# A change to a kernel

A Trainium2 kernel in Tile for eight cores. Each change is traced through the code before it is run; then its result is given, and at the end why.

## The inputs

From the reference program:

~~~python
D_MODEL = 1024
BATCH = 1
SEQ = 256
DEPTH = 2
GRID_W = 64
CTX_LEN = 256
EPS = 1e-6
CONV_CH = 512
CONV_WIDTH = 31
N_HEADS = 8
HEAD_DIM = 64
V_DIM = 2 * HEAD_DIM
QK_W = N_HEADS * 2 * HEAD_DIM
ATTN_W = N_HEADS * V_DIM
Q_BLOCK = 128
ROPE_BASE = 10000.0
POOL_CH = 512
POOL_WINDOWS = (2, 4, 8, 16)
POOL_GROUP = POOL_CH // len(POOL_WINDOWS)
N_BRANCH = 3
D_FF = -(-(8 * D_MODEL) // (3 * 256)) * 256
N_MOD = 6
COL_A = 0
COL_Q = COL_A + 2 * CONV_CH
COL_K = COL_Q + QK_W
COL_V = COL_K + QK_W
COL_P = COL_V + ATTN_W
COL_G = COL_P + POOL_CH
IN_W = COL_G + N_BRANCH * D_MODEL
kernel_name = "hybrid_conv_diffattn_pool_dit_block"
~~~

The reference program's inputs, by name, type and shape, before any split over the cores:

~~~text
x: bfloat16 [1, 256, 1024]
c: bfloat16 [1, 1024]
ctx: bfloat16 [1, 256, 1024]
c_ctx: bfloat16 [1024]
w_mod: bfloat16 [2, 1024, 6144]
b_mod: bfloat16 [2, 6144]
g_pre_mix: bfloat16 [2, 1024]
g_post_mix: bfloat16 [2, 1024]
w_in: bfloat16 [2, 1024, 7680]
b_gate: bfloat16 [2, 3072]
conv_w: bfloat16 [2, 31, 512]
conv_b: bfloat16 [2, 512]
conv_ln_g: bfloat16 [2, 512]
conv_ln_b: bfloat16 [2, 512]
w_conv_out: bfloat16 [2, 512, 1024]
lam_q1: bfloat16 [2, 64]
lam_k1: bfloat16 [2, 64]
lam_q2: bfloat16 [2, 64]
lam_k2: bfloat16 [2, 64]
subln_g: bfloat16 [2, 128]
w_attn_out: bfloat16 [2, 1024, 1024]
w_pool_group: bfloat16 [2, 4, 128, 128]
pool_scale: bfloat16 [2, 512]
w_pool_out: bfloat16 [2, 512, 1024]
w_out: bfloat16 [2, 1024, 1024]
g_pre_ffn: bfloat16 [2, 1024]
g_post_ffn: bfloat16 [2, 1024]
w_ffn_in: bfloat16 [2, 1024, 5632]
w_ffn_out: bfloat16 [2, 2816, 1024]
~~~

## The kernel

This version passes the check below. Parts that the changes do not touch are left out, as marked.

~~~python
import math
import numpy as np
import concourse.bass as bass
import concourse.tile as tile
from concourse import mybir
from concourse.masks import make_identity
BF = mybir.dt.bfloat16
F16 = mybir.dt.float16
F32 = mybir.dt.float32
ACT = mybir.ActivationFunctionType
ALU = mybir.AluOpType
AX = mybir.AxisListType
# ... lines 13 to 17 left out
def _rope_tables():
# ... lines 19 to 23 left out
    for p in range(128):
# ... lines 25 to 27 left out
        sg = -1.0 if j < 16 else 1.0
# ... lines 29 to 46 left out
def kernel(tc, ins, outs):
# ... lines 48 to 54 left out
    es = ExitStack()
    with es:
        es.enter_context(tc.manual_schedule(engines={mybir.EngineType.PE, mybir.EngineType.Activation, mybir.EngineType.DVE}))
# ... lines 58 to 60 left out
        sm = es.enter_context(tc.sbuf_pool(name="sm", bufs=3))
        psp = es.enter_context(tc.psum_pool(name="psp", bufs=8))
        def ps(name, shape=(128, 512), dt=F32):
            return psp.tile(list(shape), dt, name=name, tag="ps")
        def exch(dst, src, pattern, kind, stream, sizes=None):
            with tc.collective(replica_groups=GROUPS, shared_outs=[dst], sems=1, stream=stream) as cc:
                (r,) = cc.sems
                inc = cc.remote_dma_broadcast_einops(dst, src, remote_sem=r, sizes=sizes, **{kind: pattern})
                cc.wait_inc(r, inc, acquire=[dst])
# ... lines 70 to 81 left out
        W = [dict(), dict()]
        def win(l, key, cols):
            n = sum(c[1] for c in cols)
            t = wp.tile([128, 8, n], BF, name=f"w_{key}{l}")
            o = 0
            src = ins["w_in"][l].rearrange("(k p) c -> p k c", p=128)
            for base, n_ in cols:
                ld(t[:, :, o:o + n_], src[:, :, bass.ds(pid * n_ + base, n_)])
                o += n_
            W[l][key] = t
        def wmod_a(l):
            t = wp.tile([128, 8, 256], BF, name=f"wma{l}", tag="wma", bufs=1)
            ld(t[:], ins["w_mod"][l].rearrange("(k p) c -> p k c", p=128)[:, :, bass.ds(pid * 256, 256)])
            W[l]["ma"] = t
        def wmod_b(l):
            t = act.tile([128, 8, 512], BF, name=f"wmb{l}", tag="wmb", bufs=1)
# ... lines 98 to 100 left out
            W[l]["mb"] = t
        def wrest1(l):
            t = wp.tile([128, 4, 128], BF, name=f"w_yc{l}")
            ld(t[:], ins["w_pool_out"][l].rearrange("(g p) c -> p g c", p=128)[:, :, bass.ds(pid * 128, 128)])
            W[l]["yc"] = t
            t = wp.tile([128, 4, 128], BF, name=f"w_pg{l}")
            ld(t[:], ins["w_pool_group"][l].rearrange("g c d -> c g d"))
            W[l]["pg"] = t
            t = wp.tile([128, 4, 128], BF, name=f"w_ya{l}")
            ld(t[:], ins["w_conv_out"][l].rearrange("(q j) c -> q j c", j=4)[:, :, bass.ds(pid * 128, 128)])
            W[l]["ya"] = t
            t = wp.tile([128, 8, 128], BF, name=f"w_yb{l}")
            ld(t[:], ins["w_attn_out"][l].rearrange("(k p) c -> p k c", p=128)[:, :, bass.ds(pid * 128, 128)])
            W[l]["yb"] = t
            t = wp.tile([128, 1024], BF, name=f"w_o{l}")
            ld(t[:], ins["w_out"][l])
            W[l]["o"] = t
        def wffn(l):
            t = wp.tile([128, 2, 8, 352], BF, name=f"w_fi{l}")
            src = ins["w_ffn_in"][l].rearrange("(k p) c -> p k c", p=128)
            for kh in range(2):
                for h in range(2):
                    ld(t[:, h, 4 * kh:4 * kh + 4], src[:, 4 * kh:4 * kh + 4, bass.ds(pid * 352 + 2816 * h, 352)])
            W[l]["fi"] = t
            t = wp.tile([128, 3, 1024], BF, name=f"w_fo{l}")
            ld(t[:, 0:2], ins["w_ffn_out"][l][0:256, :].rearrange("(a p) c -> p a c", p=128))
            ld(t[0:96, 2], ins["w_ffn_out"][l][256:352, :])
            W[l]["fo"] = t
        def wgate(l):
            t = wp.tile([128, 3, 8, 128], BF, name=f"w_g{l}")
            src = ins["w_in"][l].rearrange("(k p) c -> p k c", p=128)
# ... lines 132 to 146 stand in the diff
            cw = ins["conv_w"][l]
            sl(t4[16 * l:16 * l + 15, :].rearrange("j (a c) -> j a c", a=2),
# ... lines 149 to 156 stand in the diff
        win(0, "glu", [(0, 64), (512, 64)])
        band = cst.tile([128, 2, 256], F16, name="band")
        sl(band[:], band_d[bass.ds(pid, 1), :, :, :].rearrange("o p a t -> p (o a) t"))
        lamr = cst.tile([128, 4, 2, 64], BF, name="lamr")
        for i, nm in enumerate(("lam_q1", "lam_k1", "lam_q2", "lam_k2")):
            sl(lamr[:, i], ins[nm][:, :].unsqueeze(0).to_broadcast([128, 2, 64]))
        t3 = cst.tile([64, 128], BF, name="t3")
        for i, nm in enumerate(("g_post_mix", "g_pre_ffn", "g_post_ffn")):
            sl(t3[16 * i:16 * i + 16, :], ins[nm].rearrange("l (k p) -> (l k) p", p=128))
        sl(t3[48:56, :], ins["pool_scale"].rearrange("l (k p) -> (l k) p", p=128))
        sl(t3[56:58, :], ins["subln_g"][:, :])
        sl(t3[58:64, :], ins["b_gate"].rearrange("l (s c) -> (l s) c", s=3)[:, bass.ds(pid * 128, 128)])
        xown_in = {}
        for s, nm in (("x", "x"), ("c", "ctx")):
            xown_in[s] = act.tile([32, 1024], BF, name=f"xown_in_{s}", tag=f"za{s}", bufs=1)
            sl(xown_in[s][:], ins[nm][0][bass.ds(pid * 32, 32), :])
        lnp = cst.tile([128, 2, 2, 4], BF, name="lnp")
        for i, nm in enumerate(("conv_ln_g", "conv_ln_b")):
            sl(lnp[:, i], ins[nm].rearrange("l (q j) -> q l j", j=4))
# ... lines 176 to 179 left out
        wmod_a(1)
        wmod_b(1)
        win(1, "k", [(2048, 128)])
        win(1, "q", [(1024, 128)])
        win(1, "vp", [(3072, 128), (4096, 64)])
        win(1, "glu", [(0, 64), (512, 64)])
# ... lines 186 to 188 left out
        id16 = cst.tile([128, 128], F16, name="id16")
        make_identity(nc, id16[:])
        idb = cst.tile([128, 128], BF, name="idb")
        nc.vector.tensor_copy(idb[:], id16[:])
        id32 = cst.tile([128, 128], F32, name="id32")
        m2 = cst.tile([128, 64], F16, name="m2")
        perm = cst.tile([128, 128], F16, name="perm")
        def more_consts():
            nc.vector.tensor_copy(id32[:], id16[:])
            nc.vector.tensor_add(m2[:], id16[:, 0:64], id16[:, 64:128])
            pv, iv = (t[:].rearrange("p (a b c) -> p a b c", b=2, c=16) for t in (perm, id16))
            for b in range(2):
                nc.vector.tensor_copy(pv[:, :, b], iv[:, :, 1 - b])
        ones = cst.tile([128, 1], BF, name="ones")
# ... lines 203 to 207 left out
        upad = {}
        for s in "xc":
            upad[s] = cst.tile([128, 288], F16, name=f"upad_{s}")
            nc.gpsimd.memset(upad[s][:], 0.0)
        def rsqrt_cols(name, ss, n, scale, parts=128):
# ... lines 213 to 226 left out
        def mod_part(l, keys, stream):
            n = sum(W[l][key].shape[2] // 128 for key in keys)
            pt = ps(f"mod{keys[0]}{l}", (128, n, 2))
            o = 0
            offs = []
            for key in keys:
                nk_ = W[l][key].shape[2] // 128
                for j in range(nk_):
                    for k in range(8):
                        nc.tensor.matmul(pt[:, o + j], W[l][key][:, k, j * 128:(j + 1) * 128], sc[:, :, k], start=k == 0, stop=k == 7)
                offs.append((key, o, nk_))
                o += nk_
            snd = cst.tile([128, n, 2], F32, name=f"ms{keys[0]}{l}")
            nc.vector.tensor_copy(snd[:], pt[:])
            rcv = cst.tile([128, 8, n, 2], F32, name=f"mr{keys[0]}{l}")
            exch(rcv[:], snd[:], "R p j s -> S p R j s", "repeat", stream)
            for key, o_, nk_ in offs:
                modr[key, l] = rcv[:, :, o_:o_ + nk_]
# ... lines 245 to 249 left out
        bgh = cst.tile([128, 6], F32, name="bgh")
        cwT = cst.tile([128, 34], F32, name="cwT")
        lnh = cst.tile([128, 2, 2, 4], F32, name="lnh")
        lam_init = [0.8 - 0.6 * math.exp(-0.3 * l) for l in range(2)]
        nlam = cst.tile([128, 2], F32, name="nlam")
        def vec_first():
            pt = ps("bmTp", (128, 96), BF)
            nc.tensor.transpose(pt[:], t2[:], idb[0:96, 0:96])
            nc.vector.tensor_copy(bmT[:].rearrange("p l g -> p (l g)"), pt[:])
            pt = ps("vTp0", (128, 16), BF)
            nc.tensor.transpose(pt[:], t5[:], idb[0:16, 0:16])
            nc.vector.tensor_copy(vT[:, 0:16], pt[:])
        def vec_conv():
            pt = ps("cwTp", (128, 34), BF)
            nc.tensor.transpose(pt[:], t4[:], idb[0:34, 0:34])
            nc.vector.tensor_copy(cwT[:], pt[:])
        def vec_lam():
# ... lines 267 to 274 left out
            for l in range(2):
                nc.vector.tensor_scalar(out=nlam[:, l:l + 1], in0=nlam[:, l:l + 1], scalar1=-lam_init[l], scalar2=None, op0=ALU.add)
        def vec_rest():
            pt = ps("vTp", (128, 64), BF)
            nc.tensor.transpose(pt[:], t3[:], idb[0:64, 0:64])
            nc.vector.tensor_copy(vT[:, 16:80], pt[:])
            nc.vector.tensor_scalar(out=bgh[:], in0=vT[:, 74:80], scalar1=0.5, scalar2=None, op0=ALU.mult)
# ... lines 282 to 285 left out
        def own(s):
            pt = ps(f"xown_{s}", (128, 8, 32), BF)
            for k in range(8):
                nc.tensor.transpose(pt[:, k], xown_in[s][:, k * 128:(k + 1) * 128], idb[0:32, 0:32])
            xT[s] = cst.tile([128, 8, 32], F32, name=f"xT_{s}")
            nc.scalar.copy(xT[s][:], pt[:])
        D = {}
        PW = {}
        def prep_d(l):
            D[l] = wp.tile([128, 16, 64], F16, name=f"D{l}")
            nc.vector.tensor_tensor(D[l][:], m2[:].unsqueeze(1).to_broadcast([128, 16, 64]),
                                    cwT[:, 16 * l:16 * l + 16].unsqueeze(2).to_broadcast([128, 16, 64]), op=ALU.mult)
        def prep(l):
            pgT = wp.tile([128, 4, 128], BF, name=f"pgT{l}", tag="pgT", bufs=1)
            pt = ps(f"pgTp{l}", (128, 4, 128), BF)
            for g in range(4):
                nc.tensor.transpose(pt[:, g], W[l]["pg"][:, g], idb[:])
            nc.vector.tensor_copy(pgT[:], pt[:])
            ws = wp.tile([128, 4, 128], F16, name=f"wps{l}", tag="wps", bufs=1)
            nc.vector.tensor_tensor(ws[:], W[l]["yc"][:], pscale[:, l].unsqueeze(2).to_broadcast([128, 4, 128]), op=ALU.mult)
            pw = ps(f"pw{l}", (128, 4, 128))
            for g in range(4):
                gt = pgT[:, g].rearrange("p (q j) -> p j q", j=4)
                for j in range(4):
                    nc.tensor.matmul(pw[32 * g:32 * g + 32, j], gt[:, j], ws[:, g], start=True, stop=True,
                                     tile_position=(0, 32 * g))
            PW[l] = wp.tile([128, 4, 128], F16, name=f"PW{l}")
            nc.vector.tensor_copy(PW[l][:], pw[:])
        xhat = {}
        xss = {}
        def norm_a(s):
            ss = sm.tile([128, 2], F32, name=f"ss0{s}", tag="ss0")
            xss[s] = ss
            junk = act.tile([128, 1024], BF, name=f"junk{s}", tag="zn", bufs=1)
            nc.scalar.activation(junk[:], xin[s][:, 0], ACT.Square, accum_out=ss[:, 0:1])
            junk2 = act.tile([128, 1024], BF, name=f"junk2{s}", tag="zt", bufs=1)
            nc.vector.scalar_tensor_tensor(out=junk2[:], in0=xin[s][:, 1], scalar=1.0, in1=xin[s][:, 1], op0=ALU.mult, op1=ALU.mult, accum_out=ss[:, 1:2])
        def norm_b(s):
            r = rsqrt_cols(f"x0{s}", xss[s][:], 2, 1.0 / 1024)
            xhat[s] = act.tile([128, 2, 1024], F16, name=f"xhat{s}", tag=f"rs{s}", bufs=1)
# ... lines 326 to 339 stand in the diff
            nc.vector.tensor_tensor(m[:].rearrange("p (r j) s -> p r j s", j=2), modr["ma", l],
                                    bmT[:, l, 0:16].rearrange("p (r j) -> p r j", j=2).unsqueeze(3).to_broadcast([128, 8, 2, 2]), op=ALU.add)
            A = cst.tile([128, 2, 8], F32, name=f"A1_{l}")
            for i in range(2):
                nc.vector.scalar_tensor_tensor(out=A[:, i], in0=m[:, 8:16, i], scalar=1.0, in1=gain["pm"][:, l], op0=ALU.add, op1=ALU.mult)
            for i, s in enumerate("xc"):
                mod[l, s, "A1"] = A[:, i]
                mod[l, s, "B1"] = m[:, 0:8, i]
        def mod_fin_b(l):
            m = cst.tile([128, 32, 2], F32, name=f"mB{l}")
            nc.vector.tensor_tensor(m[:].rearrange("p (r j) s -> p r j s", j=4), modr["mb", l],
                                    bmT[:, l, 16:48].rearrange("p (r j) -> p r j", j=4).unsqueeze(3).to_broadcast([128, 8, 4, 2]), op=ALU.add)
            V = cst.tile([128, 2, 3, 8], F32, name=f"V{l}")
            for i, s in enumerate("xc"):
                nc.vector.tensor_tensor(V[:, i, 0], m[:, 0:8, i], gain["om"][:, l], op=ALU.mult)
                nc.vector.scalar_tensor_tensor(out=V[:, i, 1], in0=m[:, 16:24, i], scalar=1.0, in1=gain["pf"][:, l], op0=ALU.add, op1=ALU.mult)
                nc.vector.tensor_tensor(V[:, i, 2], m[:, 24:32, i], gain["of"][:, l], op=ALU.mult)
                mod[l, s, "G1"] = V[:, i, 0]
                mod[l, s, "A2"] = V[:, i, 1]
                mod[l, s, "G2"] = V[:, i, 2]
                mod[l, s, "B2"] = m[:, 8:16, i]
        hT = {}
        h0p = {}
        for s in "cx":
            hT[s] = act.tile([128, 8, 256], F16, name=f"h0{s}", tag=f"hT{s}", bufs=1)
            for k2 in range(4):
                pt = ps(f"h0p{s}{k2}", (128, 2, 256), F16)
                h0p[s, k2] = pt
                for kk in range(2):
                    k = 2 * k2 + kk
                    for t in range(2):
                        nc.tensor.transpose(pt[:, kk, t * 128:(t + 1) * 128], xhat[s][:, t, k * 128:(k + 1) * 128], id16[:])
        mod_fin_a(0)
        for s in "cx":
            for k in range(8):
                src = h0p[s, k // 2][:, k % 2]
                a_, b_ = mod[0, s, "A1"][:, k:k + 1], mod[0, s, "B1"][:, k:k + 1]
                if k % 2 == 0 and k < 6:
# ... lines 378 to 383 stand in the diff
        gt_ = {}
        CP = {}
        ZA = {}
        OG = {}
        def mm8(dst, w, h):
# ... lines 389 to 416 stand in the diff
                nc.vector.tensor_tensor(sh[:, h], p2[:], rope[:, 1, h], op=ALU.mult)
                nc.vector.tensor_add(dst, qk[:, h], sh[:, h])
        def st_q_ctx(l):
            p = ps(f"qc{l}", (128, 256))
# ... lines 421 to 447 stand in the diff
            st = ps(f"lnst{s}{l}", (128, 2, 2))
            for t in range(2):
                for j in range(4):
                    nc.tensor.matmul(st[:, 0, t:t + 1], CP[s][:, j, t * 128:(t + 1) * 128], ones16[:], start=j == 0, stop=j == 3)
# ... lines 452 to 457 stand in the diff
            nc.vector.scalar_tensor_tensor(out=mu2[:], in0=mu[:], scalar=-512.0, in1=mu[:], op0=ALU.mult, op1=ALU.mult)
            var = sm.tile([128, 2], F32, name=f"var{s}{l}", tag="var")
# ... lines 460 to 537 stand in the diff
            for b in range(4):
                p = ps(f"{nm}p{s}{l}{b}", (128, 2, 256))
                for kk in range(2):
                    mk(2 * b + kk, p[:, kk])
                if b % 2 == 0:
# ... lines 543 to 567 stand in the diff
            for k in range(8):
                nc.tensor.matmul(p, sq[:, k], ones[:], start=k == 0, stop=k == 7)
        def tok_bc(dst, r):
            nc.tensor.matmul(dst, r.to_broadcast([32, 128]), id32[0:32, 0:32], start=True, stop=True)
        def st_sx(name, s):
            sq = act.tile([128, 8, 32], BF, name=f"sqx{name}{s}", tag="sq", bufs=3)
            nc.scalar.activation(sq[:], xT[s][:], ACT.Square)
            p = ps(f"sx{name}{s}", (32, 1))
            colsum(p[:], sq)
            sx[s] = cst.tile([32, 1], F32, name=f"sx{name}{s}")
            nc.vector.tensor_copy(sx[s][:], p[:])
        def st_post(l, s, G, A, B, nm):
            y = ps(f"y{nm}{s}{l}", (128, 8, 32))
            for R in range(8):
                nc.tensor.matmul(y[:].rearrange("p k t -> p (k t)"), id16[:], RS[s][:, R].rearrange("p k t -> p (k t)"), start=R == 0, stop=R == 7)
            sq = act.tile([128, 8, 32], BF, name=f"sqy{nm}{s}{l}", tag="sq", bufs=3)
            nc.scalar.activation(sq[:], y[:], ACT.Square)
# ... lines 585 to 614 stand in the diff
            hT[s] = act.tile([128, 8, 256], F16, name=f"h{nm}{s}{l}", tag=f"hT{s}", bufs=1)
            exch(hT[s][:], snd[:], "R p k t -> S p k (R t)", "repeat", s)
            if (l, nm) != (1, "a"):
                st_sx(f"{nm}{l}", s)
        def st_ffn(l, s):
            a = act.tile([128, 3, 256], F16, name=f"fa{s}{l}", tag=f"fa{s}", bufs=1)
            for c in range(3):
                n = 128 if c < 2 else 96
                p = ps(f"f{s}{l}{c}", (128, 512))
                for h in range(2):
                    mm8(p[0:n, h * 256:(h + 1) * 256], lambda k: W[l]["fi"][:, h, k, c * 128:c * 128 + n], hT[s])
                th = act.tile([128, 256], F16, name=f"fth{s}{l}{c}", tag="fth", bufs=2)
                nc.scalar.activation(th[0:n], p[0:n, 0:256], ACT.Tanh, scale=0.5)
# ... lines 628 to 692 stand in the diff
            for k in range(4):
                nc.tensor.transpose(pt[:, k * 128:(k + 1) * 128], xT["x"][:, 4 * h + k], id32[:])
            if h == 0:
                nc.scalar.copy(snd[:, 0:512], pt[:])
            else:
                nc.vector.tensor_copy(snd[:, 512:1024], pt[:])
        fin = act.tile([128, 2, 1024], BF, name="fin", tag="hTc", bufs=1)
        exch(fin[:], snd[:], "R (t j) c -> S (R t) j c", "repeat", "x", sizes={"j": 2})
        nc.sync.dma_start(out=out[0].rearrange("(q j) c -> q j c", j=2), in_=fin[:])
~~~

## The check

Each version is built for the chip and then run in the instruction-level simulator with its race detector on. The run must end, and the outputs must be finite and agree with the reference within bounds. A version can fail by a data race, a semaphore race, a deadlock, NaN or inf, wrong values, a read of memory that it has not written, or a refusal by the build. The simulator fills memory that was never written with NaN and refuses most reads of bytes that still belong to an earlier tile. Tile gives a tile its slot at its first write; tiles of one tag take their slots in the order in which the code first writes them, while other ready work may be reordered; a deadlock over slots is found when the kernel is built.

## Change 1, to the kernel above

~~~diff
--- before.py
+++ after.py
@@ -132,15 +132,19 @@
             for i in range(3):
                 ld(t[:, i], src[:, :, bass.ds(pid * 128 + 4608 + 1024 * i, 128)])
             W[l]["g"] = t
-        wmod_a(0)
         xin = {}
-        for s, nm in (("c", "ctx"), ("x", "x")):
+        def load_x(s, nm):
             xin[s] = act.tile([128, 2, 1024], BF, name=f"xin_{s}", tag=f"rss{s}", bufs=1)
             nc.scalar.dma_start(out=xin[s][:], in_=ins[nm][0].rearrange("(t p) d -> p t d", p=128))
+        load_x("c", "ctx")
+        wmod_a(0)
+        load_x("x", "x")
+        win(0, "k", [(2048, 128)])
         t2 = cst.tile([96, 128], BF, name="t2")
         sl(t2[:], ins["b_mod"].rearrange("l (g p) -> (l g) p", p=128))
         t5 = cst.tile([16, 128], BF, name="t5")
         sl(t5[:], ins["g_pre_mix"].rearrange("l (k p) -> (l k) p", p=128))
+        win(0, "q", [(1024, 128)])
         t4 = cst.tile([34, 128], BF, name="t4")
         nc.gpsimd.memset(t4[:], 0.0)
         for l in range(2):
@@ -149,8 +153,6 @@
                cw[0:30, bass.ds(pid * 64, 64)].rearrange("(j a) c -> j a c", a=2))
             sl(t4[16 * l + 15:16 * l + 16, 0:64], cw[30:31, bass.ds(pid * 64, 64)])
         sl(t4[32:34, 0:64], ins["conv_b"][:, bass.ds(pid * 64, 64)])
-        win(0, "k", [(2048, 128)])
-        win(0, "q", [(1024, 128)])
         rope = cst.tile([128, 2, 512], F16, name="rope")
         sl(rope[:], rope_d[:, :, :])
         win(0, "vp", [(3072, 128), (4096, 64)])
@@ -326,14 +328,12 @@
             for t in range(2):
                 nc.vector.tensor_scalar(out=xhat[s][:, t], in0=xin[s][:, t], scalar1=r[:, t:t + 1], scalar2=None, op0=ALU.mult)
         norm_a("c")
+        more_consts()
+        norm_b("c")
+        norm_a("x")
         mod_part(0, ("ma",), "m")
-        norm_a("x")
-        norm_b("c")
         norm_b("x")
-        more_consts()
         vec_first()
-        vec_conv()
-        prep_d(0)
         mod = {}
         def mod_fin_a(l):
             m = cst.tile([128, 16, 2], F32, name=f"mA{l}")
@@ -378,6 +378,9 @@
                     nc.scalar.activation(hT[s][:, k], src, ACT.Identity, scale=a_, bias=b_)
                 else:
                     nc.vector.tensor_scalar(out=hT[s][:, k], in0=src, scalar1=a_, scalar2=b_, op0=ALU.mult, op1=ALU.add)
+        def run(g):
+            for _ in g:
+                pass
         kT = {}
         vp = {}
         qT = {}
@@ -389,28 +392,37 @@
             for k in range(8):
                 nc.tensor.matmul(dst, w(k), h[:, k], start=k == 0, stop=k == 7)
         def st_k_ctx(l):
-            kT[l] = act.tile([128, 512], F16, name=f"kT{l}", tag="kT", bufs=2)
-            vp[l] = act.tile([128, 4, 192], F16, name=f"vp{l}", tag="vp", bufs=2)
             p = ps(f"kc{l}", (128, 256))
             mm8(p[:], lambda k: W[l]["k"][:, k], hT["c"])
             nc.scalar.copy(kT[l][:, 0:256], p[:])
-        def st_vp(l, s):
+        def st_vp(l, s, on_act):
             off = 0 if s == "c" else 2
             n = 192 if (l == 0 or s == "x") else 128
             p = ps(f"vp{s}{l}", (128, 2, 192))
             for t in range(2):
                 for k in range(8):
                     nc.tensor.matmul(p[:, t, 0:n], hT[s][:, k, t * 128:(t + 1) * 128], W[l]["vp"][:, k, 0:n], start=k == 0, stop=k == 7)
-            nc.vector.tensor_copy(vp[l][:, off:off + 2, 0:n], p[:, :, 0:n])
-        def st_qk_x(l):
+            if on_act:
+                nc.scalar.copy(vp[l][:, off:off + 2, 0:n], p[:, :, 0:n])
+            else:
+                nc.vector.tensor_copy(vp[l][:, off:off + 2, 0:n], p[:, :, 0:n])
+        for l in range(2):
+            kT[l] = act.tile([128, 512], F16, name=f"kT{l}", tag="kT", bufs=2)
+            vp[l] = act.tile([128, 4, 192], F16, name=f"vp{l}", tag="vp", bufs=2)
+        QK = {}
+        def qk_mm(l):
             qk = act.tile([128, 512], F16, name=f"qk16{l}", tag="zq", bufs=1)
+            QK[l] = qk
+            for key, o in (("q", 0), ("k", 256)):
+                p = ps(f"{key}x{l}", (128, 256))
+                mm8(p[:], lambda k: W[l][key][:, k], hT["x"])
+                nc.scalar.copy(qk[:, o:o + 256], p[:])
+        def qk_rope(l):
+            qk = QK[l]
             sh = act.tile([128, 512], F16, name=f"qksh{l}", tag="bs", bufs=1)
             qT[l, "x"] = act.tile([128, 256], F16, name=f"qTx{l}", tag="qTx", bufs=1)
-            for key, o, dst in (("k", 256, kT[l][:, 256:512]), ("q", 0, qT[l, "x"][:])):
-                p = ps(f"{key}x{l}", (128, 256))
-                mm8(p[:], lambda k: W[l][key][:, k], hT["x"])
+            for key, o, dst in (("q", 0, qT[l, "x"][:]), ("k", 256, kT[l][:, 256:512])):
                 h = slice(o, o + 256)
-                nc.scalar.copy(qk[:, h], p[:])
                 p2 = ps(f"{key}x2{l}", (128, 256))
                 nc.tensor.matmul(p2[:], perm[:], qk[:, h], start=True, stop=True)
                 nc.vector.tensor_tensor(qk[:, h], qk[:, h], rope[:, 0, h], op=ALU.mult)
@@ -421,27 +433,34 @@
             mm8(p[:], lambda k: W[l]["q"][:, k], hT["c"])
             qT[l, "c"] = act.tile([128, 256], F16, name=f"qTc{l}", tag="qTc", bufs=1)
             nc.scalar.mul(qT[l, "c"][:], p[:], 0.125)
-        def st_conv_pool(l, s):
+        GL, CS, PO, P, E, S2 = {}, {}, {}, {}, {}, {}
+        def cv_glu(l, s):
             p = ps(f"glu{s}{l}", (128, 256))
             mm8(p[:], lambda k: W[l]["glu"][:, k], hT[s])
             th = act.tile([64, 256], F16, name=f"gth{s}{l}", tag="gth", bufs=2)
             nc.scalar.activation(th[:], p[64:128, :], ACT.Tanh, scale=0.5)
+            GL[s] = (p, th)
+        def cv_u(l, s):
+            p, th = GL[s]
             u = upad[s]
             nc.vector.scalar_tensor_tensor(out=u[0:64, 15:271], in0=th[:], scalar=1.0, in1=p[0:64, :], op0=ALU.add, op1=ALU.mult)
             nc.scalar.copy(u[64:128, 14:270], u[0:64, 15:271])
-            snd = act.tile([64, 2, 256], F16, name=f"cps{s}{l}", tag=f"cps{s}", bufs=1)
+        def cv_pool(l, s):
+            CS[s] = act.tile([64, 2, 256], F16, name=f"cps{s}{l}", tag=f"cps{s}", bufs=1)
             pp = ps(f"pool{s}{l}", (64, 256))
             off = 0 if s == "c" else 2
             for t in range(2):
                 nc.tensor.matmul(pp[:], vp[l][:, off + t, 128:192], band[:, t], start=t == 0, stop=t == 1)
-            nc.vector.tensor_copy(snd[:, 1], pp[:])
+            nc.vector.tensor_copy(CS[s][:, 1], pp[:])
+        def cv_conv(l, s):
             pc = ps(f"conv{s}{l}", (64, 256))
             for j in range(16):
-                nc.tensor.matmul(pc[:], D[l][:, j], u[:, 2 * j:2 * j + 256], start=j == 0, stop=j == 15)
-            nc.scalar.activation(snd[:, 0], pc[:], ACT.Identity, scale=0.5, bias=cwT[0:64, 32 + l:33 + l])
+                nc.tensor.matmul(pc[:], D[l][:, j], upad[s][:, 2 * j:2 * j + 256], start=j == 0, stop=j == 15)
+            nc.scalar.activation(CS[s][:, 0], pc[:], ACT.Identity, scale=0.5, bias=cwT[0:64, 32 + l:33 + l])
             CP[s] = act.tile([128, 4, 512], F16, name=f"cpr{s}{l}", tag=f"cpr{s}", bufs=1)
-            exch(CP[s][:], snd[:].rearrange("c b f -> c (b f)"), "R (p j) f -> S (R p) j f", "repeat", "cp" + s, sizes={"j": 4})
-        def st_ln(l, s):
+            exch(CP[s][:], CS[s][:].rearrange("c b f -> c (b f)"), "R (p j) f -> S (R p) j f", "repeat", "cp" + s, sizes={"j": 4})
+        LN = {}
+        def ln_stats(l, s):
             z = CP[s][:, :, 0:256]
             zq = act.tile([128, 4, 256], BF, name=f"zq{s}{l}", tag="zq", bufs=1)
             nc.scalar.activation(zq[:], z, ACT.Square)
@@ -452,6 +471,9 @@
             for t in range(2):
                 for j in range(4):
                     nc.tensor.matmul(st[:, 1, t:t + 1], zq[:, j, t * 128:(t + 1) * 128], ones[:], start=j == 0, stop=j == 3)
+            LN[s] = st
+        def ln_r(l, s):
+            st = LN[s]
             mu = sm.tile([128, 2], F32, name=f"mu{s}{l}", tag="mu")
             nc.vector.tensor_scalar(out=mu[:], in0=st[:, 0], scalar1=1.0 / 512, scalar2=None, op0=ALU.mult)
             mu2 = sm.tile([128, 2], F32, name=f"mu2{s}{l}", tag="mu2")
@@ -460,78 +482,93 @@
             nc.vector.tensor_add(var[:], mu2[:], st[:, 1])
             nc.vector.tensor_scalar(out=var[:], in0=var[:], scalar1=0.0, scalar2=None, op0=ALU.max)
             r = rsqrt_cols(f"ln{s}{l}", var[:], 2, 1.0 / 512)
-            mr = sm.tile([128, 2], F32, name=f"mr{s}{l}", tag="mr")
-            nc.vector.tensor_tensor(mr[:], mu[:], r[:], op=ALU.mult)
+            rm = sm.tile([128, 2, 2], F16, name=f"rm{s}{l}", tag="rm")
+            nc.vector.tensor_copy(rm[:, 0], r[:])
+            nc.vector.tensor_tensor(rm[:, 1], mu[:], r[:], op=ALU.mult)
             bc = ps(f"lnb{s}{l}", (128, 2, 256))
             for t in range(2):
-                nc.tensor.matmul(bc[:, 0, t * 128:(t + 1) * 128], r[:, t:t + 1].to_broadcast([128, 128]), id32[:], start=True, stop=True)
-                nc.tensor.matmul(bc[:, 1, t * 128:(t + 1) * 128], mr[:, t:t + 1].to_broadcast([128, 128]), id32[:], start=True, stop=True)
+                for a in range(2):
+                    nc.tensor.matmul(bc[:, a, t * 128:(t + 1) * 128], rm[:, a, t:t + 1].to_broadcast([128, 128]), id16[:], start=True, stop=True)
             bs = act.tile([128, 2, 256], F16, name=f"bs{s}{l}", tag="bs", bufs=1)
             nc.scalar.copy(bs[:], bc[:])
+            LN[s] = bs
+        def ln_apply(l, s):
+            z, bs = CP[s][:, :, 0:256], LN[s]
             zn = act.tile([128, 4, 256], F16, name=f"zn{s}{l}", tag="zn", bufs=1)
+            zt = act.tile([128, 4, 256], F16, name=f"zt{s}{l}", tag="zt", bufs=1)
+            ZA[s] = act.tile([128, 4, 256], F16, name=f"za{s}{l}", tag=f"za{s}", bufs=1)
             nc.vector.tensor_tensor(zn[:], z, bs[:, 0].unsqueeze(1).to_broadcast([128, 4, 256]), op=ALU.mult)
             nc.vector.tensor_tensor(zn[:], zn[:], bs[:, 1].unsqueeze(1).to_broadcast([128, 4, 256]), op=ALU.subtract)
             for j in range(4):
                 nc.vector.tensor_scalar(out=zn[:, j], in0=zn[:, j], scalar1=lnh[:, 0, l, j:j + 1], scalar2=lnh[:, 1, l, j:j + 1], op0=ALU.mult, op1=ALU.add)
-            zt = act.tile([128, 4, 256], F16, name=f"zt{s}{l}", tag="zt", bufs=1)
-            nc.scalar.activation(zt[:], zn[:], ACT.Tanh)
-            ZA[s] = act.tile([128, 4, 256], F16, name=f"za{s}{l}", tag=f"za{s}", bufs=1)
-            nc.vector.scalar_tensor_tensor(out=ZA[s][:], in0=zt[:], scalar=1.0, in1=zn[:], op0=ALU.add, op1=ALU.mult)
-        def st_attn(l, s):
-            T = 512 if s == "x" else 256
-            nk = T // 128
-            po = ps(f"o{s}{l}", (128, 2, 128))
-            P, E, S2 = {}, {}, {}
+                if j % 2:
+                    h = slice(j - 1, j + 1)
+                    nc.scalar.activation(zt[:, h], zn[:, h], ACT.Tanh)
+            for h in (slice(0, 2), slice(2, 4)):
+                nc.vector.scalar_tensor_tensor(out=ZA[s][:, h], in0=zt[:, h], scalar=1.0, in1=zn[:, h], op0=ALU.add, op1=ALU.mult)
+        def nkeys(s):
+            return 512 if s == "x" else 256
+        def at_S(l, s):
+            T = nkeys(s)
+            PO[s] = ps(f"o{s}{l}", (128, 2, 128))
             for qt in range(2):
+                S2[qt] = sm.tile([128, 2], F32, name=f"es{s}{l}{qt}", tag="es")
                 for i in range(2):
                     P[qt, i] = ps(f"S{s}{l}{qt}{i}", (128, T))
                     nc.tensor.matmul(P[qt, i][:], qT[l, s][64 * i:64 * i + 64, qt * 128:(qt + 1) * 128], kT[l][64 * i:64 * i + 64, 0:T], start=True, stop=True)
-            for qt in range(2):
-                S2[qt] = sm.tile([128, 2], F32, name=f"es{s}{l}{qt}", tag="es")
-                for i in range(2):
-                    nm = sm.tile([128, 1], F32, name=f"nm{s}{l}{qt}{i}", tag="nm", bufs=4)
-                    nc.vector.tensor_reduce(out=nm[:], in_=P[qt, i][:], op=ALU.max, axis=AX.X, negate=True)
-                    e = act.tile([128, 512], F16, name=f"E{s}{l}{qt}{i}", tag=f"E{i}", bufs=2)
-                    nc.scalar.activation(e[:, 0:T], P[qt, i][:], ACT.Exp, bias=nm[:], accum_out=S2[qt][:, i:i + 1])
-                    E[qt, i] = e
-            pt, aT = {}, {}
-            for qt in range(2):
-                rc = sm.tile([128, 2], F32, name=f"rc{s}{l}{qt}", tag="rc")
-                nc.vector.reciprocal(rc[:], S2[qt][:])
-                nc.vector.tensor_tensor(rc[:, 1:2], rc[:, 1:2], nlam[:, l:l + 1], op=ALU.mult)
-                e1 = E[qt, 1][:, 0:T]
-                nc.vector.tensor_scalar(out=e1, in0=e1, scalar1=rc[:, 1:2], scalar2=None, op0=ALU.mult)
-                a = act.tile([128, 512], F16, name=f"a{s}{l}{qt}", tag="a", bufs=2)
-                nc.vector.scalar_tensor_tensor(out=a[:, 0:T], in0=E[qt, 0][:, 0:T], scalar=rc[:, 0:1], in1=e1, op0=ALU.mult, op1=ALU.add)
-                pt[qt] = ps(f"aT{s}{l}{qt}", (128, nk, 128), F16)
-                for k in range(nk):
-                    nc.tensor.transpose(pt[qt][:, k], a[:, k * 128:(k + 1) * 128], id16[:])
-                aT[qt] = act.tile([128, 4, 128], F16, name=f"aTs{s}{l}{qt}", tag="aT", bufs=2)
-                nc.scalar.copy(aT[qt][:, 0:nk], pt[qt][:])
-            for qt in range(2):
-                for k in range(nk):
-                    nc.tensor.matmul(po[:, qt], aT[qt][:, k], vp[l][:, k, 0:128], start=k == 0, stop=k == nk - 1)
+        def at_exp(l, s, qt, i):
+            T = nkeys(s)
+            nm = sm.tile([128, 1], F32, name=f"nm{s}{l}{qt}{i}", tag="nm", bufs=4)
+            nc.vector.tensor_reduce(out=nm[:], in_=P[qt, i][:], op=ALU.max, axis=AX.X, negate=True)
+            e = act.tile([128, 512], F16, name=f"E{s}{l}{qt}{i}", tag=f"E{i}", bufs=2)
+            nc.scalar.activation(e[:, 0:T], P[qt, i][:], ACT.Exp, bias=nm[:], accum_out=S2[qt][:, i:i + 1])
+            E[qt, i] = e
+        AM, AT = {}, {}
+        def at_a(l, s, qt):
+            T = nkeys(s)
+            rc = sm.tile([128, 2], F32, name=f"rc{s}{l}{qt}", tag="rc")
+            nc.vector.reciprocal(rc[:], S2[qt][:])
+            nc.vector.tensor_tensor(rc[:, 1:2], rc[:, 1:2], nlam[:, l:l + 1], op=ALU.mult)
+            e1 = E[qt, 1][:, 0:T]
+            nc.vector.tensor_scalar(out=e1, in0=e1, scalar1=rc[:, 1:2], scalar2=None, op0=ALU.mult)
+            AM[qt] = act.tile([128, 512], F16, name=f"a{s}{l}{qt}", tag="a", bufs=2)
+            nc.vector.scalar_tensor_tensor(out=AM[qt][:, 0:T], in0=E[qt, 0][:, 0:T], scalar=rc[:, 0:1], in1=e1, op0=ALU.mult, op1=ALU.add)
+        def at_T(l, s, qt):
+            nk = nkeys(s) // 128
+            pt = ps(f"aT{s}{l}{qt}", (128, nk, 128), F16)
+            for k in range(nk):
+                nc.tensor.transpose(pt[:, k], AM[qt][:, k * 128:(k + 1) * 128], id16[:])
+            AT[qt] = act.tile([128, 4, 128], F16, name=f"aTs{s}{l}{qt}", tag="aT", bufs=2)
+            nc.scalar.copy(AT[qt][:, 0:nk], pt[:])
+        def at_av(l, s, qt):
+            nk = nkeys(s) // 128
+            for k in range(nk):
+                nc.tensor.matmul(PO[s][:, qt], AT[qt][:, k], vp[l][:, k, 0:128], start=k == 0, stop=k == nk - 1)
+        def at_fin(l, s):
+            po = PO[s]
             ss = sm.tile([128, 2], F32, name=f"oss{s}{l}", tag="oss")
             junk = act.tile([128, 128], F32, name=f"oj{s}{l}", tag="oj", bufs=1)
             for qt in range(2):
                 nc.scalar.activation(junk[:], po[:, qt], ACT.Square, accum_out=ss[:, qt:qt + 1])
             r = rsqrt_cols(f"o{s}{l}", ss[:], 2, 1.0 / 128)
             on = act.tile([128, 2, 128], F16, name=f"on{s}{l}", tag="on", bufs=1)
+            for qt in range(2):
+                nc.vector.tensor_scalar(out=on[:, qt], in0=po[:, qt], scalar1=r[:, qt:qt + 1], scalar2=None, op0=ALU.mult)
+            return on
+        def at_send(l, s, on):
             pt = ps(f"oT{s}{l}", (128, 256), F16)
             for qt in range(2):
-                nc.vector.tensor_scalar(out=on[:, qt], in0=po[:, qt], scalar1=r[:, qt:qt + 1], scalar2=None, op0=ALU.mult)
                 nc.tensor.transpose(pt[:, qt * 128:(qt + 1) * 128], on[:, qt], id16[:])
             snd = act.tile([128, 256], F16, name=f"os{s}{l}", tag=f"os{s}", bufs=1)
             nc.scalar.activation(snd[:], pt[:], ACT.Copy, scale=subg[:, l:l + 1])
             OG[s] = act.tile([128, 8, 256], F16, name=f"og{s}{l}", tag=f"og{s}", bufs=1)
             exch(OG[s][:], snd[:], "R p f -> S p R f", "repeat", s)
-        def st_gates(l, s):
-            g = act.tile([128, 3, 256], F16, name=f"g{s}{l}", tag=f"g{s}", bufs=1)
-            for i in range(3):
-                p = ps(f"gp{s}{l}{i}", (128, 256))
-                mm8(p[:], lambda k: W[l]["g"][:, i, k], hT[s])
-                nc.scalar.activation(g[:, i], p[:], ACT.Tanh, scale=0.5, bias=bgh[:, 3 * l + i:3 * l + i + 1])
-            gt_[s] = g
+        def st_gate(l, s, i):
+            if i == 0:
+                gt_[s] = act.tile([128, 3, 256], F16, name=f"g{s}{l}", tag=f"g{s}", bufs=1)
+            p = ps(f"gp{s}{l}{i}", (128, 256))
+            mm8(p[:], lambda k: W[l]["g"][:, i, k], hT[s])
+            nc.scalar.activation(gt_[s][:, i], p[:], ACT.Tanh, scale=0.5, bias=bgh[:, 3 * l + i:3 * l + i + 1])
         RS = {}
         def rs_out(l, s, nm, mk):
             snd = act.tile([128, 8, 256], F16, name=f"{nm}s{s}{l}", tag=f"rss{s}", bufs=1)
@@ -543,25 +580,31 @@
                     nc.scalar.mul(snd[:, 2 * b:2 * b + 2], p[:], 0.5)
                 else:
                     nc.vector.tensor_scalar(out=snd[:, 2 * b:2 * b + 2], in0=p[:], scalar1=0.5, scalar2=None, op0=ALU.mult)
+                if b < 3:
+                    yield
             RS[s] = act.tile([128, 8, 8, 32], F16, name=f"{nm}r{s}{l}", tag=f"rs{s}", bufs=1)
             exch(RS[s][:], snd[:], "R p k (S t) -> S p R k t", "rearrange", s, sizes={"t": 32})
-        def st_merge(l, s):
+        M = {}
+        def merge_a(l, s):
             pa = ps(f"ya{s}{l}", (128, 512))
             for j in range(4):
                 nc.tensor.matmul(pa[:, 0:256], W[l]["ya"][:, j], ZA[s][:, j], start=j == 0, stop=j == 3)
             for j in range(4):
                 nc.tensor.matmul(pa[:, 256:512], PW[l][:, j], CP[s][:, j, 256:512], start=j == 0, stop=j == 3)
-            pb = ps(f"yb{s}{l}", (128, 256))
-            for k in range(8):
-                nc.tensor.matmul(pb[:], W[l]["yb"][:, k], OG[s][:, k], start=k == 0, stop=k == 7)
             g = gt_[s]
             m = act.tile([128, 3, 256], F16, name=f"m{s}{l}", tag=f"m{s}", bufs=1)
             nc.vector.scalar_tensor_tensor(out=m[:, 0], in0=g[:, 0], scalar=1.0, in1=pa[:, 0:256], op0=ALU.add, op1=ALU.mult)
             nc.vector.scalar_tensor_tensor(out=m[:, 2], in0=g[:, 2], scalar=1.0, in1=pa[:, 256:512], op0=ALU.add, op1=ALU.mult)
             nc.vector.tensor_add(m[:, 0], m[:, 0], m[:, 2])
-            nc.vector.scalar_tensor_tensor(out=m[:, 1], in0=g[:, 1], scalar=1.0, in1=pb[:], op0=ALU.add, op1=ALU.mult)
+            M[s] = m
+        def merge_b(l, s):
+            pb = ps(f"yb{s}{l}", (128, 256))
+            for k in range(8):
+                nc.tensor.matmul(pb[:], W[l]["yb"][:, k], OG[s][:, k], start=k == 0, stop=k == 7)
+            m = M[s]
+            nc.vector.scalar_tensor_tensor(out=m[:, 1], in0=gt_[s][:, 1], scalar=1.0, in1=pb[:], op0=ALU.add, op1=ALU.mult)
             nc.vector.tensor_add(m[:, 0], m[:, 0], m[:, 1])
-            rs_out(l, s, "mo", lambda k, d: nc.tensor.matmul(d, W[l]["o"][:, k * 128:(k + 1) * 128], m[:, 0], start=True, stop=True))
+            run(rs_out(l, s, "mo", lambda k, d: nc.tensor.matmul(d, W[l]["o"][:, k * 128:(k + 1) * 128], m[:, 0], start=True, stop=True)))
         def bct(v):
             return v.unsqueeze(2).to_broadcast([128, 8, 32])
         def colsum(p, sq):
@@ -585,30 +628,36 @@
             yg = act.tile([128, 8, 32], F32, name=f"yg{nm}{s}{l}", tag=f"yg{s}", bufs=1)
             nc.vector.tensor_tensor(yg[:], y[:], bct(G), op=ALU.mult)
             p = ps(f"cs{nm}{s}{l}", (32, 4))
+            if A is not None:
+                xy = act.tile([128, 8, 32], BF, name=f"xy{nm}{s}{l}", tag=f"xy{s}", bufs=1)
+                sg = act.tile([128, 8, 32], BF, name=f"sqg{nm}{s}{l}", tag="sq", bufs=3)
+                nc.scalar.activation(sg[:], yg[:], ACT.Square)
+            yield
             colsum(p[:, 0:1], sq)
             r1 = rsqrt_cols(f"y{nm}{s}{l}", p[:, 0:1], 1, 1.0 / 1024, parts=32)
             rb = ps(f"rb{nm}{s}{l}", (128, 2, 32))
-            tok_bc(rb[:, 0], r1[0:32, 0:1])
             if A is not None:
-                sg = act.tile([128, 8, 32], BF, name=f"sqg{nm}{s}{l}", tag="sq", bufs=3)
-                nc.scalar.activation(sg[:], yg[:], ACT.Square)
-                xy = act.tile([128, 8, 32], BF, name=f"xy{nm}{s}{l}", tag=f"xy{s}", bufs=1)
                 nc.vector.scalar_tensor_tensor(out=xy[:], in0=xT[s][:], scalar=2.0, in1=yg[:], op0=ALU.mult, op1=ALU.mult)
                 colsum(p[:, 1:2], xy)
                 colsum(p[:, 2:3], sg)
+                yield
+                tok_bc(rb[:, 0], r1[0:32, 0:1])
                 v = sm.tile([32, 2], F32, name=f"v3{nm}{s}{l}", tag="v3")
                 nc.vector.tensor_copy(v[:, 0:1], p[:, 1:2])
                 nc.vector.scalar_tensor_tensor(out=v[:, 1:2], in0=p[:, 2:3], scalar=r1[0:32, 0:1], in1=v[:, 0:1], op0=ALU.mult, op1=ALU.add)
                 nc.vector.scalar_tensor_tensor(out=v[:, 1:2], in0=v[:, 1:2], scalar=r1[0:32, 0:1], in1=sx[s][:], op0=ALU.mult, op1=ALU.add)
                 nc.vector.tensor_scalar(out=v[:, 1:2], in0=v[:, 1:2], scalar1=0.0, scalar2=None, op0=ALU.max)
                 r2 = rsqrt_cols(f"x{nm}{s}{l}", v[:, 1:2], 1, 1.0 / 1024, parts=32)
-                tok_bc(rb[:, 1], r2[0:32, 0:1])
+            else:
+                tok_bc(rb[:, 0], r1[0:32, 0:1])
             nc.vector.tensor_tensor(yg[:], yg[:], rb[:, 0].unsqueeze(1).to_broadcast([128, 8, 32]), op=ALU.mult)
             nc.vector.tensor_add(xT[s][:], xT[s][:], yg[:])
             if A is None:
                 return
             xa = act.tile([128, 8, 32], F32, name=f"xa{nm}{s}{l}", tag=f"xa{s}", bufs=1)
             nc.vector.tensor_tensor(xa[:], xT[s][:], bct(A), op=ALU.mult)
+            yield
+            tok_bc(rb[:, 1], r2[0:32, 0:1])
             nc.vector.tensor_tensor(xa[:], xa[:], rb[:, 1].unsqueeze(1).to_broadcast([128, 8, 32]), op=ALU.mult)
             snd = act.tile([128, 8, 32], F16, name=f"hs{nm}{s}{l}", tag=f"hs{s}", bufs=1)
             nc.vector.tensor_tensor(snd[:], xa[:], bct(B), op=ALU.add)
@@ -628,65 +677,140 @@
                 gg = act.tile([128, 256], F32, name=f"fg{s}{l}{c}", tag="fg", bufs=2)
                 nc.vector.scalar_tensor_tensor(out=gg[0:n], in0=th[0:n], scalar=1.0, in1=p[0:n, 0:256], op0=ALU.add, op1=ALU.mult)
                 nc.vector.tensor_tensor(a[0:n, c], gg[0:n], p[0:n, 256:512], op=ALU.mult)
+                yield
             def mk(k, d):
                 for c in range(3):
                     n = 128 if c < 2 else 96
                     nc.tensor.matmul(d, W[l]["fo"][0:n, c, k * 128:(k + 1) * 128], a[0:n, c], start=c == 0, stop=c == 2)
-            rs_out(l, s, "fo", mk)
+            yield from rs_out(l, s, "fo", mk)
         def post(l, s, nm):
             if nm == "a":
-                st_post(l, s, mod[l, s, "G1"], mod[l, s, "A2"], mod[l, s, "B2"], "a")
+                return st_post(l, s, mod[l, s, "G1"], mod[l, s, "A2"], mod[l, s, "B2"], "a")
             elif l == 0:
-                st_post(l, s, mod[0, s, "G2"], mod[1, s, "A1"], mod[1, s, "B1"], "b")
-            else:
-                st_post(l, s, mod[1, s, "G2"], None, None, "b")
+                return st_post(l, s, mod[0, s, "G2"], mod[1, s, "A1"], mod[1, s, "B1"], "b")
+            return st_post(l, s, mod[1, s, "G2"], None, None, "b")
+        def step(g, n=1):
+            for _ in range(n):
+                next(g, None)
         st_k_ctx(0)
-        st_qk_x(0)
-        st_vp(0, "c")
-        st_vp(0, "x")
+        qk_mm(0)
+        vec_conv()
+        prep_d(0)
+        st_vp(0, "c", True)
+        qk_rope(0)
+        at_S(0, "x")
+        at_exp(0, "x", 0, 0)
+        at_exp(0, "x", 0, 1)
+        st_vp(0, "x", False)
+        cv_glu(0, "x")
+        at_exp(0, "x", 1, 0)
+        cv_u(0, "x")
+        at_exp(0, "x", 1, 1)
         vec_lam()
-        st_conv_pool(0, "x")
+        cv_glu(0, "c")
+        at_a(0, "x", 0)
+        cv_u(0, "c")
+        cv_pool(0, "x")
+        cv_conv(0, "x")
+        at_T(0, "x", 0)
+        at_a(0, "x", 1)
+        cv_pool(0, "c")
+        cv_conv(0, "c")
+        at_av(0, "x", 0)
+        at_T(0, "x", 1)
+        st_q_ctx(0)
+        at_av(0, "x", 1)
         vec_rest()
+        on = at_fin(0, "x")
+        st_gate(0, "x", 0)
+        st_gate(0, "x", 1)
+        at_send(0, "x", on)
+        at_S(0, "c")
         nc.vector.tensor_scalar(out=lnh[:], in0=lnp[:], scalar1=0.5, scalar2=None, op0=ALU.mult)
-        st_attn(0, "x")
-        st_conv_pool(0, "c")
-        st_q_ctx(0)
-        st_gates(0, "x")
+        for qt in range(2):
+            for i in range(2):
+                at_exp(0, "c", qt, i)
+        st_gate(0, "x", 2)
+        at_a(0, "c", 0)
+        st_gate(0, "c", 0)
+        at_T(0, "c", 0)
+        at_a(0, "c", 1)
+        st_gate(0, "c", 1)
+        at_av(0, "c", 0)
+        at_T(0, "c", 1)
+        ln_stats(0, "x")
+        at_av(0, "c", 1)
+        on = at_fin(0, "c")
+        ln_r(0, "x")
+        st_gate(0, "c", 2)
+        at_send(0, "c", on)
         for s in "xc":
             own(s)
             st_sx("0", s)
-        st_attn(0, "c")
-        st_gates(0, "c")
+        ln_apply(0, "x")
         mod_part(0, ("mb",), "m")
-        st_ln(0, "x")
         prep(0)
-        st_merge(0, "x")
-        st_ln(0, "c")
+        ln_stats(0, "c")
+        merge_a(0, "x")
+        ln_r(0, "c")
+        merge_b(0, "x")
+        ln_apply(0, "c")
         mod_fin_b(0)
-        st_merge(0, "c")
-        post(0, "x", "a")
+        merge_a(0, "c")
+        merge_b(0, "c")
+        run(post(0, "x", "a"))
         mod_part(1, ("ma", "mb"), "m")
-        post(0, "c", "a")
-        st_ffn(0, "x")
+        run(post(0, "c", "a"))
+        run(st_ffn(0, "x"))
         mod_fin_a(1)
         mod_fin_b(1)
-        st_ffn(0, "c")
+        fc = st_ffn(0, "c")
+        step(fc, 3)
+        px = post(0, "x", "b")
+        step(px)
+        step(fc, 2)
+        step(px)
+        run(fc)
+        run(px)
         prep_d(1)
         prep(1)
-        post(0, "x", "b")
-        post(0, "c", "b")
+        qk_mm(1)
+        qk_rope(1)
+        st_vp(1, "x", False)
+        cv_glu(1, "x")
+        cv_u(1, "x")
+        cv_pool(1, "x")
+        cv_conv(1, "x")
+        pc = post(0, "c", "b")
+        step(pc)
+        st_gate(1, "x", 0)
+        step(pc)
+        st_gate(1, "x", 1)
+        step(pc)
+        st_gate(1, "x", 2)
+        run(pc)
         st_k_ctx(1)
-        st_qk_x(1)
-        st_vp(1, "x")
-        st_vp(1, "c")
-        st_conv_pool(1, "x")
-        st_attn(1, "x")
-        st_gates(1, "x")
-        st_ln(1, "x")
-        st_merge(1, "x")
-        post(1, "x", "a")
-        st_ffn(1, "x")
-        post(1, "x", "b")
+        at_S(1, "x")
+        st_vp(1, "c", True)
+        for qt in range(2):
+            for i in range(2):
+                at_exp(1, "x", qt, i)
+        ln_stats(1, "x")
+        at_a(1, "x", 0)
+        at_T(1, "x", 0)
+        at_a(1, "x", 1)
+        at_av(1, "x", 0)
+        at_T(1, "x", 1)
+        at_av(1, "x", 1)
+        ln_r(1, "x")
+        on = at_fin(1, "x")
+        at_send(1, "x", on)
+        ln_apply(1, "x")
+        merge_a(1, "x")
+        merge_b(1, "x")
+        run(post(1, "x", "a"))
+        run(st_ffn(1, "x"))
+        run(post(1, "x", "b"))
         snd = act.tile([32, 1024], BF, name="osnd", tag="zt", bufs=1)
         for h in range(2):
             pt = ps(f"fin{h}", (32, 512))
~~~

### Trace

1. The hunks in order.
- Loads: `load_x` splits the xin loads around `wmod_a(0)`; `win(0,"k")` and `win(0,"q")` move up.
- Norms: `more_consts` and `norm_b("c")` move ahead of `norm_a("x")` and `mod_part(0,("ma",))`; `vec_conv` and `prep_d(0)` move to after `qk_mm(0)`.
- `run` added. kT and vp tiles are made in one loop; `st_vp` gains `on_act`; `st_qk_x` becomes `qk_mm` (tag zq) and `qk_rope` (tag bs).
- Conv/pool splits into `cv_glu`, `cv_u`, `cv_pool`, `cv_conv`; LN into `ln_stats`, `ln_r`, `ln_apply`, with F16 `rm` replacing F32 `mr`.
- Attention splits into seven functions sharing dicts `P`, `E`, `S2`, `AM`, `AT`, `PO`; gates go one at a time.
- `rs_out`, `st_post`, `st_ffn` become generators; merge splits in two; the call order at the end is rewritten.

2. Early constants: who writes them before the first read? `perm` is written by `more_consts()`, before `qk_rope`. `cwT` comes from `vec_conv()`, then `prep_d(0)` reads it and `m2`; `cv_conv(0,"x")` follows. `nlam`: `vec_lam()` stands directly before `cv_glu(0,"c")` and the first `at_a`. `bgh`: `vec_rest()` precedes `st_gate(0,"x",0)`. `lnh` is scaled after `at_S(0,"c")`, ahead of `ln_apply(0,"x")`. The lines that set `subg` and `pscale` are left out; `vec_rest` precedes both readers, `at_send` and `prep`.

3. Generators: is any body never run, or left half run? `merge_b` wraps its call in `run(...)`; `st_ffn` uses `yield from`. `fc` yields 3 times in the c loop and 3 in `rs_out` (`if b < 3`). `step(fc, 3)` ends after c=2, `step(fc, 2)` after b=0 and b=1, `run(fc)` does b=2, b=3, the `RS["c"]` assignment and the exchange. `px`: first step builds y, sq, yg, sg; second does the column sums and r1; `run(px)` does tok_bc, r2, xT, then snd, exchange and `st_sx`. `pc` takes three steps, then `run(pc)`. With A None the first part yields and then `return` ends it under `run`. No body is dropped.

4. Late reads in those bodies. `px` reads `RS["x"]`, set by `run(st_ffn(0, "x"))`. `post` builds its arguments at call time: `mod[1,s,"A1"]` needs `mod_fin_a(1)`, which stands before `px`. `G1` needs `mod_fin_b(0)`, before `run(post(0, "x", "a"))`. `sx["x"]` is read in px's third part, and the newest `st_sx` by then is that of post "a", as the formula wants. `pc` reads `RS["c"]` after `run(fc)`. The names resolve.

5. PSUM slots: PE, ACT and DVE follow program order, so a ninth tile first written before an older one's last access can deadlock. Eight `h0p` tiles fill all 8 slots; the mod and vTp0 tiles are drained by earlier DVE copies, and the next writer, `kc0`, comes after the hT reads. `at_S(0,"x")`: `PO` is only named, not written, so 4 live S tiles. After two `at_exp`: 2. `st_vp` is transient, at most 3. `cv_glu` x: 3; `at_exp` 10: 2; `cv_u`: 1; `at_exp` 11: 0. Then glu c, pool, conv and aT come and go singly. `at_av(0,"x",0)` makes PO live; with aT and qc at most 2, freed in `at_fin`. For c: 4 S plus a gate at most. Then PO, aT, lnst: 3 at most. In the px/fc weave, y is read for the last time before the first yield, leaving cs, rb and one ffn tile: about 3. Layer 1: at most 4 S plus vp. After the hT reads, never near 9.

6. Do woven groups in one bank clear each other's bits? `at_av(..,0)` ends its group on po[:, 0] before `at_av(..,1)` starts po[:, 1]; `start` clears bits, not data, as the Trainium skill's PSUM page states. The columns of `p` and `st` are likewise filled one group after another. In `st_post`, `rsqrt_cols` reads `p[:, 0:1]` while colsum writes columns 1 and 2 of the same bank; both name one tile, so Tile orders the two engines by bank, and the edge points backwards in program order.

7. SBUF tags with one buffer. zq: qk16 of layer 0 is last read in `qk_rope(0)`, before `ln_stats(0,"x")`; then zq c, then qk16 of layer 1. bs: qksh0, bs x (read in `ln_apply(0,"x")`), bs c (`ln_r(0,"c")`, later), qksh1 after `ln_apply(0,"c")`. zn and zt: x applied fully before c. za: `xown_in` is read by `own(s)` for both streams before `ln_apply(0,"x")`. on: `at_send(0,"x",on)` precedes `at_fin(0,"c")`. No holder is needed after its successor's first write.

8. Tags with more buffers. es (3): the fourth tile, c qt1, needs x qt0, whose reader `at_a(0,"x",0)` is far earlier. E0 and E1 (2 each): both x tiles consumed by `at_a` before any c `at_exp`. a and aT (2) follow qt order. sq (3): sqy, sqg and sqx, and fc uses none. The tag inside `rsqrt_cols` is left out; between r1's creation and its last read in px stand only fc parts, which call no rsqrt.

9. Does a shared dict entry get overwritten early? `at_S(0,"c")` replaces `P` and `S2` after both x `at_a` calls. `AM[0]` for c is set after `at_T(0,"x",1)`; `AT` likewise follows `at_av(0,"x",1)`. `LN[s]` changes from st to bs, each consumed in order. `gt_["x"]` for layer 1 is replaced after `merge_b(0,"x")`. hT["x"] of layer 1 is set by px before `qk_mm(1)` and remains through the gates.

10. Data coverage. `cv_pool(0,"x")` reads `vp[0][:, 2:4, 128:192]`, written by `st_vp(0,"x",False)` with n=192. Layer 1 c writes n=128, and `at_av` reads only 0:128. `at_S(1,"x")` reads kT[1][0:512]: 256:512 from `qk_rope(1)`, 0:256 from `st_k_ctx(1)` directly before. `CS[s]` has both planes written (pool, then conv) before its exchange.

11. New operands. `nc.scalar.copy(vp...)` reads PSUM and writes SBUF, allowed for ScalarE. `rm` and `id16` are both F16; one nonzero term per output, so the sum adds no error. F16 rounding of r is about 5e-4 relative, and `bs` was F16 already. With EPS 1e-6, r is at most about 1000, inside F16, if the left-out `rsqrt_cols` uses EPS. `rm` holds 8 bytes per partition, as `mr` did: no growth.

12. Load and exchange queues: `wmod_b(1)` waits on one wmb buffer until `mod_part(0,("mb",))`. The work newly placed before that call is LN of x, which needs no new weight. Exchange order (m, cpx, cpc, x, c, m) is the same on every core; each dst has its own tag and its earlier readers stand before it. How the waits are queued is in the library.

13. Weighing: no fault found. The riskiest accesses are the px/fc weave and the slots held across split functions; `run(fc)` before `run(px)`, and `PO` first written only in `at_av`, close them. Remaining doubt rests on left-out helpers and on exchange ordering. The forecast is that it passes.

Verdict before the run: it passes the check (chance of passing: 86 in 100).

### Result

The version passed the check.

## Why change 1 passed

A near version deadlocked:

~~~text
concourse.bass_interp.DeadlockException: Deadlock detected!
Tile bmTp_358 (needed by I-359, InstMatmult from kernel.py::259) is waiting for a slot of tag 'ps' of pool 'psp' (bufs=8); all of that tag's slots are held by h0pc0_317, h0pc1_322, h0pc2_327, h0pc3_332, h0px0_338, h0px1_343, h0px2_348, h0px3_353.
Tile wmb1_193 (needed by I-194, InstDMACopy from kernel.py::74) is waiting for a slot of tag 'wmb' of pool 'act' (bufs=1); all of that tag's slots are held by wmb0_170.
If the tiles on a line above must be live at the same time, raise bufs= for their tag or give some of them another tag.
[cut]
~~~

From that version to this one:

~~~diff
--- before.py
+++ after.py
@@ -334,4 +334,5 @@
         mod_part(0, ("ma",), "m")
         norm_b("x")
+        vec_first()
         mod = {}
         def mod_fin_a(l):
@@ -369,5 +370,4 @@
                     for t in range(2):
                         nc.tensor.transpose(pt[:, kk, t * 128:(t + 1) * 128], xhat[s][:, t, k * 128:(k + 1) * 128], id16[:])
-        vec_first()
         mod_fin_a(0)
         for s in "cx":
@@ -745,4 +745,7 @@
         st_gate(0, "c", 2)
         at_send(0, "c", on)
+        for s in "xc":
+            own(s)
+            st_sx("0", s)
         ln_apply(0, "x")
         mod_part(0, ("mb",), "m")
@@ -753,7 +756,4 @@
         merge_b(0, "x")
         ln_apply(0, "c")
-        for s in "xc":
-            own(s)
-            st_sx("0", s)
         mod_fin_b(0)
         merge_a(0, "c")
~~~

The tightest place is the PSUM pool, `psp` with `bufs=8` and the single tag `ps`. The `h0p` loop writes eight tiles, two streams by four `k2`, and none is released until the `nc.scalar.activation` and `nc.vector.tensor_scalar` calls that fill `hT` read it. Those calls take `a_` and `b_` from `mod[0, s, "A1"]` and `mod[0, s, "B1"]`, which `mod_fin_a(0)` makes from `bmT` and gains that rest on `vec_first()`.

In this version `vec_first()` stands right after `norm_b("x")`. Its tiles `bmTp` and `vTp0` take their slots before any `h0p` tile, and the DVE copies that free them wait on nothing from that loop.

The near version had `vec_first()` after that loop, so `bmTp` was a ninth tile. The message says so: `bmTp_358` waits while all slots are held by `h0pc0_317` to `h0px3_353`. PE and DVE run in written order under `manual_schedule`, so the hT reads could not come first, and they need `bmT` anyway. The rule comes from the message and the code.

The `wmb1_193` line is likely a consequence: `wmb0_170` is freed only by `mod_part(0, ("mb",), "m")`, which lies behind the blocked transpose. The diff's other move, of `own(s)` ahead of `ln_apply(0, "x")`, concerns the one-buffer `za` tags and not this message. After the `hT` reads, the split attention keeps at most four score tiles live with one or two others.

On a chip. No chip run of this version is shown, and a pass in the simulator leaves that open.

The trace in hindsight. The forecast was right. Step 5 decided it: "Eight `h0p` tiles fill all 8 slots", with the earlier copies draining the mod and vTp0 tiles. It did not name `vec_first()` before the loop as the protecting line, and step 13 put the greatest risk elsewhere, in the weave and `PO`. Its later peaks recount to four score tiles plus a gate, vp or similar tile, well below nine.

Step 6's bank claim holds: `start` clears bits, and each column group ends before the next opens. Step 7's order for `za` holds, since `own(s)` stands before `ln_apply(0, "x")`. 

Steps 2, 8 and 11 rested on left-out lines (`subg`, `pscale`, `rsqrt_cols`), step 12 on the library's queueing; the pass settles these doubts for the check only.

To carry over. When a manually scheduled kernel fills every slot of a PSUM tag and releases them only after a later computation, check that whatever that computation needs from the same tag is written and copied out before the filling loop.
